# A change to a kernel

A Trainium2 kernel in raw Bass. Each change is traced through the code before it is run; then its result is given, and at the end why.

## The inputs

From the reference program:

~~~python
D_MODEL = 1024
BATCH = 1
SEQ = 512
DEPTH = 2
ATTN_HEADS = 8
ATTN_HEAD_DIM = 64
ATTN_WIDTH = ATTN_HEADS * ATTN_HEAD_DIM
IDX_HEADS = 4
IDX_HEAD_DIM = 64
MAX_TOPK = 256
Q_BLOCK = 128
HGRN_HEADS = 4
HGRN_KEY_DIM = 128
HGRN_VAL_DIM = 128
HGRN_F_WIDTH = HGRN_HEADS * HGRN_KEY_DIM
HGRN_WIDTH = HGRN_HEADS * HGRN_VAL_DIM
HGRN_CHUNK = 64
D_FF = -(-8 * D_MODEL // (3 * 256)) * 256
ROPE_THETA = 10000.0
EPS = 1e-6
IN_WIDTHS = (ATTN_WIDTH, ATTN_WIDTH, ATTN_WIDTH,
             IDX_HEADS * IDX_HEAD_DIM, IDX_HEAD_DIM, IDX_HEADS,
             HGRN_F_WIDTH, HGRN_F_WIDTH, HGRN_WIDTH, HGRN_WIDTH,
             D_MODEL, D_MODEL)
D_IN = sum(IN_WIDTHS)
DEPTH_2 = 1
N_META = 16
GRID_W = 64
HEAD_DIM = 64
A_HEADS = 8
A_KV_HEADS = 2
A_GROUP = A_HEADS // A_KV_HEADS
A_WIDTH = A_HEADS * HEAD_DIM
A_KV_WIDTH = A_KV_HEADS * HEAD_DIM
B_HEADS = 4
B_VDIM = 2 * HEAD_DIM
B_WIDTH = B_HEADS * B_VDIM
MIX_WIDTH = A_WIDTH + B_WIDTH
_drawn_inputs = setup_inputs
def setup_inputs(seed=0):
    out = dict(first_inputs(seed))
    for name, value in second_inputs(seed + 1).items():
        if name != "x":
            out[name + "_2"] = value
    return out
def setup_inputs(seed=0):
    import zlib
    import numpy as np
    out = dict(_drawn_inputs(seed))
    spreads = {}
    factors = {'norm_mix': 4.128,
     'norm_ffn': 3.59,
     'q_norm': 8.0,
     'k_norm': 8.0,
     'hgrn_norm': 8.0,
     'hgrn_lower_bound': 4.838,
     'a_q_norm_g_2': 8.0,
     'a_k_norm_g_2': 8.0,
     'b_lambda_q2_2': 21.706,
     'b_lambda_k2_2': 64.0,
     'meta_tokens_2': 3.763,
     'b_q_norm_g_2': 8.0,
     'b_k_norm_g_2': 8.0,
     'b_lambda_q1_2': 5.399,
     'b_lambda_k1_2': 8.0,
     'b_subln_g_2': 8.0,
     'ffn_norm_g_2': 8.0}
    for name, (base, spread) in spreads.items():
        noise = np.random.default_rng([zlib.crc32(name.encode()), seed]).standard_normal(out[name].shape)
        drawn = base * np.exp(spread * noise) if base else spread * noise
        out[name] = __import__('jax').numpy.asarray(drawn.astype(out[name].dtype))
    for name, factor in factors.items():
        out[name] = (out[name] * factor).astype(out[name].dtype)
    return out
~~~

## The kernel

This version passes the check below. Parts that the changes do not touch are left out, as marked.

~~~python
from contextlib import ExitStack
import numpy as np
import concourse.bass as bass
from concourse import mybir
F32 = mybir.dt.float32
F32R = mybir.dt.float32r
I32 = mybir.dt.int32
ACT = mybir.ActivationFunctionType
ALU = mybir.AluOpType
AX = mybir.AxisListType
P = 128
D = 1024
T = 512
KT = D // P
TB = T // P
LAYERS = 2
# ... lines 17 to 22 left out
AH, AD = 8, 64
# ... lines 24 to 30 left out
NKEYS = [P * (b + 1) for b in range(TB)]
# ... lines 32 to 35 left out
C_INV = C_MASK + LEVELS * 64
# ... lines 37 to 43 left out
L2 = LAYERS
GRID = 64
R2_NAMES = ("qa0", "qa1", "qa2", "qa3", "qb0", "qb1", "qb2", "qb3", "ka0", "kb0", "kb1", "kb2", "kb3", "mk")
C2_COSA, C2_SINA, C2_COSB, C2_SINB = (TM * i for i in range(4))
C2_W = 4 * TM
R0, Q0 = 11 * LAYERS, 8 * LAYERS
# ... lines 50 to 66 left out
def weight_plan():
    chunks, tiles, ready, midway = [], [], {}, [0]
    def tile(name, bank, chunk_end=True):
# ... lines 70 to 72 left out
    def first_mixer(l):
        for i, n in enumerate(("ik", "iq0", "iq1", "q0", "q1", "q2", "q3", "k0", "k1", "k2", "k3")):
# ... lines 75 to 95 left out
    def second_mixer(l):
        for i, n in enumerate(R2_NAMES[:-1]):
# ... lines 98 to 108 left out
    for l in range(LAYERS + 1):
# ... lines 110 to 128 left out
    bank = dict(tiles)
    seq, before, last, used = {}, {}, {}, [0] * NB
    for n, b in tiles:
        before[n], last[b] = last.get(b), n
        seq[n] = used[b]
        used[b] += not counted_apart(n[1])
# ... lines 135 to 141 stand in the diff
LAG = 2
LAM_INIT = 0.8 - 0.6
def turns_before(u):
# ... lines 145 to 150 left out
def program(nc, wst, xin, pos, cst, vec, cst2, meta, gates, out):
    chunks, index, ready, bankof, seq, before = weight_plan()
    ctx = ExitStack()
    with ctx:
        origin = -(-nc.sbuf_base // 32) * 32
        def sbt(name, kb, *dims, dt=F32):
            shape = [P, *dims]
            return nc.alloc_sbuf_tensor_at(name, shape, dt, offset=origin + int(kb * 1024))
        x_sb = sbt("x_sb", 0, KT, T)
# ... lines 160 to 169 left out
        WK = 107.25
# ... lines 171 to 184 left out
        p_sb = [sbt("p_sb0", WK + 73, 4, T), sbt("p_sb1", WK + 48, 4, T)]
# ... lines 186 to 227 left out
        posi = sbt("posi", WK, T, dt=I32)
        ang, kk, rr, rc = (sbt(f"ang{i}", WK + 2 + 2 * i, T) for i in range(4))
        ps = ctx.enter_context(nc.psum_tensor("ps", [P, 8 * 512], F32))
        def bank(b, lo=0, n=512):
            return ps[:, 512 * b + lo:512 * b + lo + n]
# ... lines 233 to 235 left out
        ones, ident, block, causal = (kc[:, P * i:P * i + P] for i in range(4))
        inv = kc[:, C_INV:C_INV + 1]
# ... lines 238 to 248 left out
        pos_dma = sem("pos_dma")
        x_dma = [sem(f"x_dma{i}") for i in range(4)]
        tab_done = sem("tab_done")
        x_new = sem("x_new")
# ... lines 253 to 274 left out
        t_ready = [sem("t_ready0"), sem("t_ready1")]
        t_taken = [sem("t_taken0"), sem("t_taken1")]
# ... lines 277 to 318 left out
        out_dma = sem("out_dma")
# ... lines 320 to 351 left out
        def taken(eng, name):
            l, n = name
            if n.startswith(("wo", "dn")):
# ... lines 355 to 357 left out
                else:
                    eng.wait_ge(x_new, 8 * (2 * l + (kind == "dn")) + i + 1)
            elif n.startswith("ph"):
                eng.wait_ge(stage_used, 8 * l + int(n[2:]) + 1)
            elif n[0] == "g" and n[1].isdigit():
                eng.wait_ge(gs_ready, FT * l + int(n[1:]) + 1)
            elif n.startswith("u"):
# ... lines 365 to 369 left out
            def step(ins):
                n[0] += 1
                ins.then_inc(s, 1)
                return n[0]
            def after(k):
                eng.wait_ge(s, k)
            return step, after
        @blk.sync
        def _(eng):
            xt = xin.rearrange("(k p) t -> p k t", p=P)
            for i in range(4):
                eng.dma_start(x_sb[:, 2 * i:2 * i + 2, :], xt[:, 2 * i:2 * i + 2, :]).then_inc(x_dma[i], 16)
# ... lines 382 to 387 left out
                for s in range(WSLOTS):
                    eng.wait_ge(w_used, r * WSLOTS + (s + 1 - WSLOTS))
                    load(r * WSLOTS + s, s)
# ... lines 391 to 399 stand in the diff
            def split(c, s, landed):
                eng.wait_ge(w_dma[s], landed)
                eng.sem_inc(w_seen, 1)
                for i, part in enumerate((slice(0, 512), slice(512, 1024))):
# ... lines 404 to 406 left out
                    eng.tensor_tensor(w_lo[s][:, part], w_raw[s][:, part], w_hi[s][:, part].bitcast(F32), ALU.subtract)\
# ... lines 408 to 422 left out
            def splits(lo, hi):
# ... lines 424 to 427 left out
                    with eng.Fori(first, last) as r:
                        for s in range(WSLOTS):
                            split(r * WSLOTS + s, s, r * 16 + 16)
# ... lines 431 to 438 stand in the diff
            between = index[(L2, "wo2")]
            splits(done, between)
            softmax_weights()
# ... lines 442 to 444 left out
        def _(eng):
# ... lines 446 to 448 left out
            eng.dma_start(posi[:, :], pos.to_broadcast([P, T])).then_inc(pos_dma, 16)
            lbv = [small[:, 64 + 4 * i:68 + 4 * i] for i in range(8)]
            def tables():
# ... lines 452 to 457 left out
                eng.activation(sin_t[:, :], rr[:, :], ACT.Sin).then_inc(tab_done, 1)
# ... lines 459 to 465 left out
            def square(n, j, half=None):
# ... lines 467 to 469 left out
                elif half == 0:
                    eng.wait_ge(x_half, n // 2)
                else:
                    eng.wait_ge(x_new, 8 * (n - 1) + j + 1)
# ... lines 474 to 477 left out
                eng.activation(dst[:, cols], x_sb[:, j, cols], ACT.Square).then_inc(sq_ready, 1)
# ... lines 479 to 485 left out
            def normalise(n):
                square(n, 7, 0)
                for half, cols in enumerate(HALVES):
# ... lines 489 to 496 left out
            def scaled_top(n, j):
                if n == 2 * L2 + 1:
                    eng.wait_ge(w_used, index[(L2, "wo7")] + 1)
                else:
                    eng.wait_ge(x_new, 8 * (n - 1) + j + 1)
                g = V_NORM + 8 * n + j
                eng.activation(h_hi[:, j, :], x_sb[:, j, :], ACT.Copy, scale=vecs[:, g:g + 1]).then_inc(hi_ready, 1)
# ... lines 504 to 542 left out
            for l in range(LAYERS):
# ... lines 544 to 546 left out
                for r, n in enumerate(("ik", "iq0", "iq1")):
# ... lines 548 to 576 left out
                for u in range(12):
                    nk = NKEYS[1 + u // 4]
# ... lines 579 to 595 left out
                def results(p):
                    eng.wait_ge(y_ready, 4 * l + p + 1)
                    eng.activation(ya[:, p, :], bank(6), ACT.Copy).then_inc(y_taken, 1)
                def exps(p, lo, hi):
                    eng.wait_ge(negm_ready, 4 * l + p + 1)
                    for n in range(lo, hi):
                        b, i = n // 2, n % 2
                        x = p_sb[i][:, b, 0:NKEYS[b]]
                        eng.activation(x, x, ACT.Exp, scale=AD ** -0.5, bias=small[:, 8 + n:9 + n],
                                       accum_out=small[:, 32 + n:33 + n]).then_inc(p_exp, 1)
                def turned(p):
                    for b in range(TB):
                        eng.wait_ge(t_ready[0], 16 * l + 4 * p + b + 1)
# ... lines 609 to 615 stand in the diff
                    free(eng.activation(hq_sb[:, i, :] if i < 4 else hg_sb[:, i - 4, :], acc(n), ACT.Copy), n)
                exps(0, 0, 6)
                filled(0)
                exps(0, 6, 8)
                filled(1)
                for p in range(PAIRS_1):
                    turned(p)
                    if p + 1 < PAIRS_1:
# ... lines 624 to 626 left out
                        results(p)
                        filled(2 * p + 3)
                eng.wait_ge(s_ready, 32 * (l + 1))
# ... lines 630 to 636 stand in the diff
                if l:
                    for h in range(HH):
# ... lines 639 to 644 stand in the diff
                eng.activation(fl, fl, ACT.Exp, scale=-1.0).then_inc(prep_a, 1)
                hql = hq_sb[:, :, :].rearrange("p a b -> p (a b)")
                eng.activation(hql, hql, ACT.Silu).then_inc(hq_ready, 1)
# ... lines 648 to 681 left out
                for h in range(HH):
# ... lines 683 to 687 left out
                    if h == HH - 1:
                        eng.wait_ge(w_used, index[(l, "gate15")] + 1)
# ... lines 690 to 706 left out
                def fetch(i):
# ... lines 708 to 710 left out
                    elif i == 0:
# ... lines 712 to 730 left out
                if l == LAYERS - 1:
                    eng.wait_ge(yh_ready, 4 * LAYERS)
# ... lines 733 to 836 left out
        def _(eng):
# ... lines 838 to 847 left out
            def norm(n, between={}):
                g = V_NORM + 8 * n
                for half, cols in enumerate(HALVES):
                    eng.wait_ge(rstd_ready, rstd_before(n) + half + 1)
                    done = tiles_before(n) + 8 * half
                    for j in range(KT + 1):
                        if j < KT:
                            if j >= 2:
                                eng.wait_ge(h_ready, done + j - 1)
                            eng.scalar_tensor_tensor(htb[j % 2][:, cols], x_sb[:, j, cols], vecs[:, g + j:g + j + 1],
                                                     rstd[:, cols], ALU.mult, ALU.mult).then_inc(ht_ready, 1)
                        if j:
                            i = j - 1
                            eng.wait_ge(hi_ready, done + i + 1)
                            eng.tensor_tensor(h_lo[:, i, cols], htb[i % 2][:, cols], h_hi[:, i, cols].bitcast(F32),
                                              ALU.subtract).then_inc(h_ready, 1)
                        if half == 0 and j in between:
                            between[j]()
            def scaled_rest(n, j):
                g = V_NORM + 8 * n + j
# ... lines 868 to 873 stand in the diff
                after(step(eng.tensor_tensor(lbv[0], b0, b1, ALU.max)))
                after(step(eng.tensor_tensor(lbv[1], b0, lbv[0], ALU.subtract)))
                eng.tensor_tensor(lbv[2], b1, lbv[0], ALU.subtract).then_inc(tab_done, 1)
                eng.wait_ge(tab_done, 3)
                after(step(eng.tensor_tensor(lbv[3], lbv[1], lbv[2], ALU.add)))
# ... lines 879 to 881 left out
                after(step(eng.tensor_tensor(lbv[3], lbv[1], lbv[2], ALU.add)))
                after(step(eng.tensor_tensor(lbv[3], lbv[3], lbv[1], ALU.subtract)))
                after(step(eng.tensor_scalar(lbv[5], lbv[3], -1.0, 1.0, ALU.mult, ALU.add)))
                after(step(eng.tensor_scalar(lbv[7], lbv[3], 0.0, NEG, ALU.is_le, ALU.mult)))
# ... lines 886 to 903 stand in the diff
                after(step(eng.tensor_scalar(kk[:, :], rc[:, :], float(np.pi), float(-2 * np.pi), ALU.is_gt, ALU.mult)))
                after(step(eng.tensor_tensor(rc[:, :], rc[:, :], kk[:, :], ALU.add)))
                eng.tensor_scalar(rc[:, :], rc[:, :], float(np.pi), float(-np.pi), ALU.min, ALU.max).then_inc(tab_done, 1)
                eng.wait_ge(tab_done, 8)
            def add_square(n, j):
                done = sums_before(n)
                eng.wait_ge(sq_ready, squares_before(n) + j + 1)
                if j >= 2:
                    eng.wait_ge(sum_done, done + j - 1)
                eng.tensor_tensor(ssum[:, :], ssum[:, :], sqb[j % 2][:, :], ALU.add).then_inc(sum_done, 1)
            def residual(l, kind, i, half=None):
                a = acc((l, f"{kind}{i}" + ("b" if half else "")))
                if half is None:
                    eng.tensor_tensor(x_sb[:, i, :], x_sb[:, i, :], a, ALU.add).then_inc(x_new, 1)
                else:
                    x = x_sb[:, i, HALVES[half]]
                    eng.tensor_tensor(x, x, a[:, 0:HALF], ALU.add).then_inc(x_new if half else x_half, 1)
            def add_residual(n, l, kind):
                behind = kind == "wo"
                for i in range(KT):
                    if i == KT - 1 and not behind and l < L2:
                        add_square(n + 1, i - 1)
# ... lines 926 to 931 left out
                    if i >= 2 and (behind or l < L2 and i < KT - 1):
                        add_square(n + 1, i - 1)
# ... lines 934 to 940 left out
            def ffn(l):
                chunk0 = index[(l, "g0")]
                eng.wait_ge(rstd_ready, rstd_before(2 * l + 1) + 1)
                def tile(r, s):
# ... lines 945 to 955 left out
                    eng.tensor_tensor(a_lo[:, i, :].rearrange("p o t -> p (o t)"), ft[s][:, :],
                                      a_hi[:, i, :].rearrange("p o t -> p (o t)").bitcast(F32), ALU.subtract)\
# ... lines 958 to 961 left out
            def meta_norm():
# ... lines 963 to 971 left out
                eng.tensor_tensor(hm_lo[:, :, :], sqm[:, :, :], hm_hi[:, :, :].bitcast(F32), ALU.subtract)\
                   .then_inc(hm_ready, 1)
                eng.wait_ge(lam_exp, 1)
                after(step(eng.tensor_tensor(small[:, 52:53], small[:, 50:51], small[:, 51:52], ALU.subtract)))
                after(step(eng.tensor_scalar(small[:, 52:53], small[:, 52:53], -1.0, -LAM_INIT, ALU.mult, ALU.add)))
                after(step(eng.tensor_scalar(small[:, 53:54], vecs[:, V_SUB:V_SUB + 1], 1.0 - LAM_INIT, None, ALU.mult)))
            def rope_2(r):
# ... lines 979 to 1000 left out
                after(step(eng.tensor_tensor(rt3[:, 0:w], rt3[:, 0:w], rt4[:, 0:w], ALU.add)))
# ... lines 1002 to 1005 left out
                elif n[0] == "k":
# ... lines 1007 to 1024 left out
            def difference(t):
# ... lines 1026 to 1030 left out
                eng.scalar_tensor_tensor(x[:, 2 * b, :], x[:, 2 * b, :], small[:, 32 + c:33 + c], x[:, 2 * b + 1, :],
                                         ALU.mult, ALU.add).then_inc(wb_ready, 1)
# ... lines 1033 to 1042 left out
            def result_lower(u):
                eng.wait_ge(ysp_hi, 8 * L2 + u + 1)
                eng.tensor_tensor(h_lo[:, u, :], bank(7) if u < PAIRS_A else osb2[:, :], h_hi[:, u, :].bitcast(F32),
                                  ALU.subtract).then_inc(ysp_lo, 1)
            def result_scaled(h):
                eng.wait_ge(ors2_ready, h + 1)
                eng.scalar_tensor_tensor(osb2[:, :], osb2[:, :], small[:, 53:54], ors2[:, :], ALU.mult, ALU.mult)\
                   .then_inc(yb_ready, 1)
            for l in range(LAYERS):
# ... lines 1052 to 1059 stand in the diff
                def rope(r):
                    i = r - 3
                    dst = iqk[:, r, :] if r < 3 else q_sb[:, i, :] if i < 4 else k_sb[:, i - 4, :]
                    name = (l, ("ik", "iq0", "iq1")[r] if r < 3 else f"q{i}" if i < 4 else f"k{i - 4}")
# ... lines 1064 to 1080 left out
                    if r < 3:
                        rows = slice(0, AD if r == 0 else P)
                        eng.tensor_tensor(dst[rows, :], rt1[rows, :], rt2[rows, :], ALU.add).then_inc(rope_done, 1)
                    else:
                        after(step(eng.tensor_tensor(rt1[:, :], rt1[:, :], rt2[:, :], ALU.add)))
# ... lines 1086 to 1093 left out
                for u in range(12):
                    b, h = 1 + u // 4, u % 4
                    nk = NKEYS[b]
# ... lines 1097 to 1100 left out
                    else:
                        eng.wait_ge(relu_used, 12 * l + u)
                        ins = eng.scalar_tensor_tensor(score[:, b - 1, 0:nk], relu_t[u % 2][:, 0:nk], w,
                                                       score[:, b - 1, 0:nk], ALU.mult, ALU.add)
                    ins.then_inc(relu_used, 1)
                eng.wait_ge(relu_used, 12 * (l + 1))
                for b in (1, 2, 3):
                    dg = score[:, b - 1, b * P:(b + 1) * P]
                    last[b] = step(eng.tensor_tensor(dg, dg, causal, ALU.add))
                m8 = {b: small[:, 32 + 8 * (b - 1):40 + 8 * (b - 1)] for b in (1, 2, 3)}
                for i in range(8):
                    for _ in range(2):
                        for b in (1, 2, 3):
                            after(last[b])
                            last[b] = step(eng.max(m8[b], score[:, b - 1, 0:NKEYS[b]]))
                        for b in (1, 2, 3):
                            after(last[b])
                            s = score[:, b - 1, 0:NKEYS[b]]
                            last[b] = step(eng.match_replace(s, m8[b], s, MARK))
                    rope(3 + i)
                for b in (1, 2, 3):
                    after(last[b])
                    k = step(eng.tensor_scalar(bias_t[:, BOFF[b]:BOFF[b] + NKEYS[b]], score[:, b - 1, 0:NKEYS[b]],
                                               -2.0e38, NEG, ALU.is_gt, ALU.mult))
                after(k)
                for p in range(PAIRS_1):
                    if p:
                        eng.wait_ge(t_ready[0], 16 * l + 4 * p)
                    for n in range(8):
                        b, i = n // 2, n % 2
                        nk = NKEYS[b]
                        eng.wait_ge(s_ready, 32 * l + 8 * p + n + 1)
                        eng.tensor_tensor_reduce(p_sb[i][:, b, 0:nk], bank(SCORE_BANKS[b % 2][i], 0, nk),
                                                 bias_t[:, BOFF[b]:BOFF[b] + nk], 1.0, MARK,
                                                 ALU.add, ALU.max, small[:, n:n + 1]).then_inc(s_taken, 1)
# ... lines 1136 to 1139 left out
                    for n in range(8):
                        b, i = n // 2, n % 2
                        x = p_sb[i][:, b, 0:NKEYS[b]]
                        eng.tensor_scalar(x, x, small[:, 40 + n:41 + n], None, ALU.mult).then_inc(p_norm, 1)
                    for b in range(TB):
                        eng.wait_ge(t_ready[1], 16 * l + 4 * p + b + 1)
# ... lines 1146 to 1160 stand in the diff
                    for h in range(HH):
                        k = step(eng.scalar_tensor_tensor(b_sb[:, h, :], f_sb[:, h, :], lbv[6][:, h:h + 1],
                                                          b_sb[:, h, :], ALU.subtract, ALU.max, reverse0=True))
                    after(k)
                    k = step(eng.tensor_tensor(xf[0], bf, xf[1], ALU.subtract))
                else:
                    k = step(eng.tensor_scalar(xf[0], xf[1], -1.0, None, ALU.mult))
                eng.tensor_tensor(fl, fl, xf[1], ALU.add).then_inc(prep_v, 1)
                after(k)
                for h in range(HH):
                    for t in range(TB):
                        cols = slice(t * P, (t + 1) * P)
                        kb = step(eng.tensor_tensor_scan(b_sb[:, h, cols], ones, xl[0][:, h, cols], 0.0,
                                                         ALU.mult, ALU.add))
                eng.wait_ge(prep_a, 3 * l + 3)
                if l:
                    for h in range(HH):
                        kb = step(eng.tensor_scalar(f_sb[:, h, :], f_sb[:, h, :], lbv[5][:, h:h + 1], None,
                                                    ALU.mult))
                eng.tensor_copy(small[:, 112:113], small[:, 126:127]).then_inc(keys_ready, 1)
                after(kb)
# ... lines 1182 to 1186 left out
                def exponent(j):
# ... lines 1188 to 1190 left out
                    if j <= LEVELS:
# ... lines 1192 to 1194 left out
                        step(eng.tensor_tensor(xa, ref, ba, ALU.subtract))
                        eng.tensor_tensor(xb, bb, ref, ALU.subtract).then_inc(lvd, 1)
                    elif j == 9:
                        b3 = bf.rearrange("p (n t) -> p n t", t=P)
                        tot = b3[:, :, P - 1:P].to_broadcast([P, 16, P])
                        eng.tensor_tensor(x.rearrange("p (n t) -> p n t", t=P), tot, b3, ALU.subtract)\
# ... lines 1201 to 1212 left out
                for i in range(LEVELS + 1):
                    exponent(i + 2)
                    eng.wait_ge(lv_mm, 8 * l + i + 1)
                    if i == 0:
                        m = ident.bitcast(I32)
                        for n in range(16):
                            ins = eng.copy_predicated(af[:, n * P:(n + 1) * P], m, ps[:, 1024 + n * P:1024 + (n + 1) * P])
                            if n < 15:
                                step(ins)
                    else:
                        w = 1 << (i - 1)
                        eng.wait_ge(lv_taken, 8 * l + i)
                        o = af.rearrange("p (n s w) -> p n s w", s=2, w=w)[:, :, 1, :]\
# ... lines 1226 to 1240 left out
                def lower_y(i):
                    eng.wait_ge(ysp_hi, 8 * l + i + 1)
                    src = ya[:, i, :] if i < 4 else yh[:, i - 4, :]
                    eng.tensor_tensor(h_lo[:, i, :], src, h_hi[:, i, :].bitcast(F32), ALU.subtract).then_inc(ysp_lo, 1)
# ... lines 1245 to 1256 left out
                for i in range(KT):
# ... lines 1258 to 1265 left out
                    eng.tensor_tensor(mt[i % 2][:, :], mt1[:, :], mt2[:, :], ALU.add).then_inc(m_ready, 1)
                    eng.wait_ge(m_top, 8 * l + i + 1)
                    eng.tensor_tensor(m_lo[:, i, :], mt[i % 2][:, :], m_hi[:, i, :].bitcast(F32), ALU.subtract)\
# ... lines 1269 to 1271 left out
                if l == LAYERS - 1:
# ... lines 1273 to 1299 left out
        def _(eng):
# ... lines 1301 to 1304 left out
            def product(o, w_h, w_l, x_h, x_l, first, final, tokens_stationary=False):
                terms = ((w_l, x_h), (w_h, x_l), (w_h, x_h))
                for i, (w, x) in enumerate(terms):
# ... lines 1308 to 1314 left out
            def chunk(name):
                c = index[name]
                eng.wait_ge(w_ready, 2 * c + 2)
                return c
            def half_chunk(name):
                c = index[name]
                eng.wait_ge(w_ready, 2 * c + 1)
                return c
            def gemm(name, x_h=h_hi, x_l=h_lo):
                c = half_chunk(name)
                o = begin(name)
                for k in range(KT):
                    if k == KT // 2:
                        chunk(name)
                    m = product(o, *weights(c, k), x_h[:, k, :], x_l[:, k, :], k == 0, k == KT - 1)
                m.then_inc(w_used, 1)
            def gemm_first(names, n):
                cs = [chunk(x) for x in names]
                os = [begin(x) for x in names]
                for half, cols in enumerate(HALVES):
                    for k in range(KT):
                        if half == 0 and k == 4:
                            mean_square(n, 1)
                        eng.wait_ge(h_ready, tiles_before(n) + 8 * half + k + 1)
                        for c, o in zip(cs, os):
                            m = product(o[:, cols], *weights(c, k), h_hi[:, k, cols], h_lo[:, k, cols],
                                        k == 0, k == KT - 1)
                            if half and k == KT - 1:
                                m.then_inc(w_used, 1)
            def gemm_tokens(l, n, then=None):
                for c4 in range(4):
                    c = half_chunk((l, f"{n}{c4}"))
                    for t in range(TB):
# ... lines 1348 to 1357 left out
                        elif c4 == 3:
# ... lines 1359 to 1378 left out
            def wide(l, i, r):
                for n in "gu":
                    name = (l, f"{n}{i}")
                    c, b = index[name], bankof[name]
# ... lines 1383 to 1392 left out
            def ffn(l):
# ... lines 1394 to 1403 left out
                for n in ("g1", "u1"):
                    gemm((l, n))
# ... lines 1406 to 1408 left out
                for i in range(2 + (FT - 2) // 6 * 6, FT):
                    gemm((l, f"g{i}"))
                    gemm((l, f"u{i}"))
                for n in range(KT - len(tail(l, "dn"))):
                    o = begin((l, f"dn{n}"))
                    for k in range(FT):
# ... lines 1415 to 1417 left out
                        elif i % 8 == 4:
# ... lines 1419 to 1424 left out
                        elif k == FT - 1:
                            m.then_inc(acc_ready, 1)
                    if n == 0 and l == LAYERS - 1:
                        meta_sums()
                for n in tail(l, "dn"):
                    for half, cols in enumerate(HALVES):
                        o = begin((l, f"dn{n}" + ("b" if half else "")))[:, 0:HALF]
                        for k in range(FT):
                            i = n * FT + k
                            c = index[(l, f"dn{i // 8}")] if half else chunk((l, f"dn{i // 8}"))
# ... lines 1435 to 1439 left out
                        if not half:
                            m.then_inc(acc_ready, 1)
            for l in range(LAYERS):
# ... lines 1443 to 1453 stand in the diff
                    if i >= 2:
                        eng.wait_ge(rrs_ready, 8 * l + i - 1)
                    eng.matmul(bank(6 + i % 2), block, rsq[i % 2][:, :], start=True, stop=True).then_inc(rms_ready, 1)
                gemm((l, "q1"))
                eng.wait_ge(iw_ready, l + 1)
                rows = slice(AD, AD + IH)
                for t in range(TB):
                    m = eng.transpose(bank(6, IH * t, IH), iwt[rows, t * P:(t + 1) * P], ident[rows, rows])
                m.then_inc(iwt_ready, 1)
                gemm((l, "q2"))
# ... lines 1464 to 1466 left out
                for u in range(12):
# ... lines 1468 to 1471 left out
                    eng.matmul(bank(6 + u % 2, 0, NKEYS[b]), iqk[rows, 1 + h // 2, b * P:(b + 1) * P],
                               iqk[rows, 0, 0:NKEYS[b]], start=True, stop=True).then_inc(is_ready, 1)
                gemm((l, "q3"))
                eng.wait_ge(relu_ready, 12 * (l + 1))
                for i in range(4):
                    gemm((l, f"k{i}"))
                    head_sums(3 + i)
                gemm_tokens(l, "v", lambda c4: head_sums(7 + c4))
                def scores(p):
                    for n in range(8):
# ... lines 1482 to 1487 stand in the diff
                        rows = slice(64 * i, 64 * i + 64)
                        eng.matmul(bank(SCORE_BANKS[b % 2][i], 0, NKEYS[b]), q_sb[rows, p, b * P:(b + 1) * P],
                                   k_sb[rows, p, 0:NKEYS[b]], start=True, stop=True).then_inc(s_ready, 1)
                for i in range(4):
                    gemm((l, f"f{i}"))
                eng.wait_ge(rope_done, 11 * (l + 1))
                eng.wait_ge(rrs_ready, 8 * (l + 1))
                def values(p):
                    for i in range(2):
                        eng.wait_ge(t_taken[i], 16 * l + 4 * p + 4)
                    if p:
                        eng.wait_ge(y_taken, 4 * l + p)
                    for kb in range(TB):
                        for i in range(2):
                            h, rows = 2 * p + i, slice(64 * i, 64 * i + 64)
                            m = eng.matmul(ps[rows, 512 * 6 + kb * P:512 * 7], v_sb[:, kb, h * AD:(h + 1) * AD],
                                           pt_sb[i][:, kb, kb * P:T], start=kb == 0, stop=kb == TB - 1)
                    m.then_inc(y_ready, 1)
                def transposes(p):
# ... lines 1507 to 1516 stand in the diff
                scores(0)
                fill(0)
                fill(1)
                for p in range(PAIRS_1):
                    transposes(p)
                    if p + 1 < PAIRS_1:
                        scores(p + 1)
                        fill(2 * p + 2)
                        values(p)
                        fill(2 * p + 3)
                eng.wait_ge(s_taken, 32 * (l + 1))
                gemm_tokens(l, "hv", lambda c4: None if c4 else values(PAIRS_1 - 1))
                def level(i):
                    if i == 0:
                        eng.wait_ge(keys_ready, l + 1)
                        eng.wait_ge(hq_ready, l + 1)
                        taken(eng, (l, "hv2"))
                        taken(eng, (l, "hv3"))
                        for t in t_taken:
# ... lines 1536 to 1552 left out
                def gate_step(i):
                    for g in GATE_STEPS[i]:
                        gemm((l, f"gate{g}"))
# ... lines 1556 to 1566 left out
                for h in range(HH):
# ... lines 1568 to 1570 left out
                    for n, (a, b) in enumerate(pairs):
# ... lines 1572 to 1582 left out
                    for b in range(TB):
                        for a in range(b + 1):
                            vt = hv_sb[:, a, h * P:(h + 1) * P]
                            mat = a_sb[:, h, b * P:(b + 1) * P] if a == b else \
                                cross[h % 2][:, pairs.index((a, b)) * P:(pairs.index((a, b)) + 1) * P]
# ... lines 1588 to 1590 left out
                for i in range(KT):
# ... lines 1592 to 1594 left out
                    for half, n in enumerate(("pa", "ph")):
                        o = begin((l, f"{n}{i}"))
                        for k in range(4):
                            kk = 4 * half + k
                            eng.wait_ge(ysp_lo, 8 * l + kk + 1)
                            m = product(o, *weights(c, kk), h_hi[:, kk, :], h_lo[:, kk, :], k == 0, k == 3)
# ... lines 1601 to 1609 left out
                for i in range(2, KT):
                    gemm((l, f"wo{i}"), m_hi, m_lo)
                eng.wait_ge(ors_ready, 4 * (l + 1))
                ffn(l)
            gemm_first([(L2, f"qa{i}") for i in range(4)], 2 * L2)
            def meta_keys(i, name):
                c = index[name]
# ... lines 1617 to 1627 left out
            for i in range(4):
                gemm((L2, f"qb{i}"))
                for r in ((0, 1), (2, 3), (4,), (5,))[i]:
                    head_sums_2(r)
            for i, n in enumerate(R2_NAMES[8:13]):
# ... lines 1633 to 1643 left out
            for t in range(TB):
# ... lines 1645 to 1649 left out
                elif t == 2:
                    eng.wait_ge(kmt_ready, 1)
                    for j in range(5):
                        m = eng.transpose(bank(5, META * j, META), kmt[0:META, j * P:(j + 1) * P],
                                          ident[0:META, 0:META])
# ... lines 1655 to 1661 left out
            for c4 in range(4):
                c = chunk((L2, f"vb{c4}"))
                for t in range(TB + 1):
# ... lines 1665 to 1676 left out
                    elif c4 == 3:
# ... lines 1678 to 1694 left out
            def transposes(t):
# ... lines 1696 to 1700 left out
                for i in range(2):
# ... lines 1702 to 1707 left out
                    for kb in range(TB):
                        m = eng.transpose(bank(4 + i, kb * P, P), pe[u % 2][:, row, at + kb * P:at + (kb + 1) * P], ident)
                    m.then_inc(t2_ready[i], 1)
            def transposes_meta(u):
                if u > PAIRS_A:
                    eng.wait_ge(ors2_ready, u - PAIRS_A)
                elif u:
# ... lines 1715 to 1717 left out
                for b in range(TB):
                    at = 2 * b * TM + T
                    m = eng.transpose(bank(6, b * P, P)[0:w, :], flat[:, at:at + w], ident)
                m.then_inc(tm_ready, 1)
            def values(u):
# ... lines 1723 to 1729 left out
                elif u <= PAIRS_A:
# ... lines 1731 to 1733 left out
                if u < PAIRS_A:
                    rows = [slice(64 * i, 64 * i + 64) for i in range(2)]
                    for kb in range(TB):
                        for i in range(2):
                            eng.matmul(ps[rows[i], 512 * 7:512 * 8], va_sb[:, kb, rows[i]], pt2[i][:, kb, :],
                                       start=kb == 0, stop=False)
# ... lines 1740 to 1742 left out
                else:
                    cols = slice((u - PAIRS_A) * P, (u - PAIRS_A + 1) * P)
                    for kb in range(TB):
                        eng.matmul(bank(7), vb_sb[:, kb, cols], pt2[0][:, kb, :], start=kb == 0, stop=False)
# ... lines 1747 to 1775 left out
            for i in range(4, KT):
                gemm((L2, f"wo{i}"))
# ... lines 1778 to 1781 left out
PAIRS = np.arange(AD) // 2 + AD // 2 * (np.arange(AD) % 2)
A_ORDER = np.arange(AH * AD).reshape(2, 4, AD).transpose(1, 0, 2).reshape(-1)
def weight_stream(w_in, w_pa, w_ph, w_out, w_ffn_in, w_ffn_out, w_in_2, w_out_2, w_gate_2, w_up_2, w_down_2):
    chunks = weight_plan()[0]
    out = np.zeros((len(chunks), P, 1024), np.float32)
    off = dict(q=0, k=512, v=1024, iq=1536, ik=1792, iw=1856, hq=1860, f=2372, hv=2884, hg=3396, gate=3908,
               qa=0, ka=512, va=640, qb=768, kb=1280, vb=1792)
    for c, (l, name) in enumerate(chunks):
# ... lines 1790 to 1792 left out
        if kind == "ik":
            out[c].reshape(P, KT, P)[:, :, 0:AD + IH] = \
                tiles_of(w, np.concatenate([1792 + PAIRS, 1856 + np.arange(IH)])).reshape(P, KT, AD + IH)
        elif kind in ("q", "k", "iq"):
            out[c] = tiles_of(w, off[kind] + P * n + np.concatenate([PAIRS, AD + PAIRS]))
        elif kind == "qa":
            out[c] = tiles_of(w[:, A_ORDER], cols)
        elif kind in ("v", "hv", "vb"):
            out[c] = tiles_of(w[2 * P * n:2 * P * (n + 1)], slice(off[kind], off[kind] + 512))
        elif kind in off:
            out[c] = tiles_of(w, slice(off[kind] + P * n, off[kind] + P * (n + 1)))
        elif kind == "pr":
            both = np.concatenate([w_pa[l], w_ph[l]], axis=0)
            out[c] = tiles_of(both, cols)
        elif kind == "wo":
            rows = np.concatenate([A_ORDER, np.arange(512, 1024)]) if l == L2 else np.arange(1024)
            out[c] = tiles_of((w_out[l] if l < L2 else w_out_2[0])[rows], cols)
        elif kind == "g":
            out[c] = tiles_of(w_ffn_in[l] if l < L2 else w_gate_2[0], cols)
        elif kind == "u":
            w = w_ffn_in[l][:, DFF:] if l < L2 else w_up_2[0]
            out[c] = tiles_of(w, cols)
        elif kind == "dn":
# ... lines 1816 to 1820 left out
def constants():
    c = np.zeros((P, C_W), np.float32)
    i = np.arange(P)
# ... lines 1824 to 1826 left out
    c[:, C_CAUSAL:C_CAUSAL + P] = np.where(i[None] <= i[:, None], 0, NEG)
    for j in range(LEVELS):
        w = 1 << j
        t = np.arange(64)
# ... lines 1831 to 1833 left out
    inv = (10000.0 ** (-np.arange(0, AD, 2, dtype=np.float64) / AD)).astype(np.float32)
    c[:, C_INV] = inv[i % AD // 2]
    c[:, C_SIGN] = np.where(i % 2 == 0, -1, 1)
    return c
def constants_2():
    c = np.zeros((P, C2_W), np.float32)
    i = np.arange(P)
    t = np.arange(T, dtype=np.float32)
    def inverse(n):
        return (10000.0 ** (-np.arange(0, n, 2, dtype=np.float64) / n)).astype(np.float32)
    rows, cols = np.floor(t / GRID).astype(np.float32), (np.arange(T) % GRID).astype(np.float32)
    axial = np.concatenate([rows[:, None] * inverse(AD // 2), cols[:, None] * inverse(AD // 2)], axis=1)
    axial = np.concatenate([axial, np.zeros((META, AD // 2), np.float32)], axis=0)
    line = np.concatenate([t + META, np.arange(META, dtype=np.float32)])[:, None] * inverse(AD)
    for at, ang in ((C2_COSA, axial), (C2_COSB, line)):
        a = ang.astype(np.float32).astype(np.float64)[:, i % AD // 2].T
        c[:, at:at + TM], c[:, at + TM:at + 2 * TM] = np.cos(a), np.sin(a) * np.where(i % 2 == 0, -1, 1)[:, None]
    return c
def vectors(norm_mix, norm_ffn, q_norm, k_norm, hgrn_norm, lower, attn_norm_2, ffn_norm_2, aq, ak, bq, bk,
            sub, lq1, lk1, lq2, lk2):
    v = np.zeros((P, V_W), np.float32)
    i = np.arange(P)
    pair, swap = PAIRS[i % AD], PAIRS[(i ^ 1) % AD]
    norms = [g[l] for l in range(L2) for g in (norm_mix, norm_ffn)] + [attn_norm_2[0], ffn_norm_2[0]]
    for n, g in enumerate(norms):
# ... lines 1859 to 1867 left out
    for n, g in enumerate((lq1, lk1, lq2, lk2)):
        v[0:64, V_LAM + n] = g[0]
    return v
def arrays_of(i):
    meta = np.ascontiguousarray(i["meta_tokens_2"].T.reshape(KT, P, META).transpose(1, 0, 2).reshape(P, -1))
# ... lines 1873 to 1893 left out
~~~

## The check

Each version is built for the chip and then run in the instruction-level simulator with its race detector on. The run must end, and the outputs must be finite and agree with the reference within bounds. A version can fail by a data race, a semaphore race, a deadlock, NaN or inf, wrong values, a read of memory that it has not written, or a refusal by the build. The simulator fills memory that was never written with NaN and refuses most reads of bytes that still belong to an earlier tile. The race detector takes semaphore waits and drains, with what follows from them, as order. Queue order serves between TensorE's matmuls and transposes, except in the row-tile case below; on another engine it does not order a compute instruction's write after an earlier compute instruction's read, whatever the distance. It also counts as data races, when nothing orders them, two engines on one PSUM bank and 32-partition quadrant, reads included; two matmuls from different row tiles of one tiling mode into one bank and quadrant; and two Pool instructions in which different Q7 cores both read or both write the same 16 partitions, the cores being counted from each operand's start partition. A wait on an engine's compute instruction covers its earlier compute instructions. Most reads of SBUF or PSUM bytes last written under another tensor's name are refused, padding included.

## Change 1, to the kernel above

~~~diff
--- before.py
+++ after.py
@@ -135,7 +135,8 @@
     index = {n: i for i, n in enumerate(chunks)}
     return chunks, index, ready, bank, seq, before
 PAIRS_1 = AH // 2
-SCORE_BANKS = ((1, 2), (3, 7))
+SCORE_BANKS = ((3, 7), (1, 2))
+TURN_BANKS = ((4, 5), (1, 2))
 UNITS = 8
 PAIRS_A = 4
 STEPS = TB * UNITS
@@ -391,9 +392,10 @@
             for c in range(rounds * WSLOTS, len(chunks)):
                 eng.wait_ge(w_used, c - WSLOTS + 1)
                 load(c, c % WSLOTS)
-            eng.wait_ge(x_new, 16 * (LAYERS + 1))
-            eng.dma_start(out.rearrange("(k p) t -> p k t", p=P), x_sb[:, :, :]).then_inc(out_dma, 16)
-            eng.wait_ge(out_dma, 16)
+            for i in range(KT):
+                eng.wait_ge(x_new, 16 * LAYERS + KT + i + 1)
+                eng.dma_start(out[i * P:(i + 1) * P, :], x_sb[:, i, :]).then_inc(out_dma, 16)
+            eng.wait_ge(out_dma, 16 * KT)
         @blk.gpsimd
         def _(eng):
             rounds = len(chunks) // WSLOTS
@@ -431,8 +433,8 @@
                 for c in range(max(lo, first * WSLOTS, last * WSLOTS), hi):
                     split(c, c % WSLOTS, 16 * (c // WSLOTS + 1))
             done = 0
-            for n in range(2, 2 * L2 + 1, 2):
-                ahead = index[(n // 2, "ik" if n < 2 * L2 else "qa0")] + 4
+            for n in range(0, 2 * L2 + 1, 2):
+                ahead = index[(n // 2, "ik" if n < 2 * L2 else "qa0")] + (4 if n else 2)
                 splits(done, ahead)
                 eng.wait_ge(h_ready, tiles_before(n) + 16)
                 done = ahead
@@ -609,7 +611,7 @@
                         if p and b == 0:
                             eng.wait_ge(y_ready, 4 * l + p)
                         eng.activation(pt_sb[0][:, 0:b + 1, b * P:(b + 1) * P],
-                                       bank(4, 0, NKEYS[b]).rearrange("p (k q) -> p k q", q=P),
+                                       bank(TURN_BANKS[b % 2][0], 0, NKEYS[b]).rearrange("p (k q) -> p k q", q=P),
                                        ACT.Copy).then_inc(t_taken[0], 1)
                 def filled(i):
                     n = (l, f"hq{i}" if i < 4 else f"hg{i - 4}")
@@ -630,7 +632,6 @@
                 fl = f_sb[:, :, :].rearrange("p a b -> p (a b)")
                 xf = [x[:, :, :].rearrange("p a b -> p (a b)") for x in xl]
                 eng.activation(xf[0], fl, ACT.Exp, scale=-1.0).then_inc(prep_a, 1)
-                results(PAIRS_1 - 1)
                 taken(eng, (l, "hg2"))
                 taken(eng, (l, "hg3"))
                 eng.wait_ge(prep_v, 2 * l + 1)
@@ -639,6 +640,7 @@
                         k = step(eng.activation(b_sb[:, h, :], xl[0][:, h, :], ACT.Ln,
                                                 scale=lbv[3][:, h:h + 1], bias=small[:, 126:127]))
                 eng.activation(xf[1], xf[0], ACT.Ln, bias=small[:, 126:127]).then_inc(prep_a, 1)
+                results(PAIRS_1 - 1)
                 for t in range(TB):
                     free(eng.activation(hv_sb[:, t, :], acc((l, f"hv{t}")), ACT.Copy), (l, f"hv{t}"))
                 eng.wait_ge(prep_v, 2 * l + 2)
@@ -868,6 +870,20 @@
                 eng.wait_ge(hi_ready, tiles_before(n) + j + 1)
                 eng.scalar_tensor_tensor(h_lo[:, j, :], x_sb[:, j, :], vecs[:, g:g + 1], h_hi[:, j, :].bitcast(F32),
                                          ALU.mult, ALU.subtract).then_inc(h_ready, 1)
+            def angles():
+                eng.wait_ge(pos_dma, 16)
+                after(step(eng.tensor_copy(ang[:, :], posi[:, :])))
+                after(step(eng.tensor_scalar(ang[:, :], ang[:, :], inv, None, ALU.mult)))
+                magic = 1.5 * 2.0 ** 23
+                after(step(eng.tensor_scalar(kk[:, :], ang[:, :], float(1 / (2 * np.pi)), magic, ALU.mult, ALU.add)))
+                after(step(eng.tensor_scalar(kk[:, :], kk[:, :], magic, None, ALU.subtract)))
+            def reduced_angles():
+                c1 = 6.28125
+                c2 = float(np.floor((2 * np.pi - c1) * 2 ** 17) / 2 ** 17)
+                c3 = float(2 * np.pi - c1 - c2)
+                for j, c in enumerate((c1, c2, c3)):
+                    after(step(eng.scalar_tensor_tensor(rr[:, :], kk[:, :], -c, rr[:, :] if j else ang[:, :],
+                                                        ALU.mult, ALU.add)))
             def tables():
                 lbv = [small[:, 64 + 4 * i:68 + 4 * i] for i in range(8)]
                 b0, b1 = vecs[:, V_LB:V_LB + 4], vecs[:, V_LB + 4:V_LB + 8]
@@ -886,18 +902,6 @@
                 eng.tensor_scalar(lbv[6], lbv[3], 2.0 ** -60, None, ALU.max).then_inc(tab_done, 1)
                 eng.wait_ge(tab_done, 5)
                 after(step(eng.tensor_tensor(lbv[6], lbv[6], lbv[7], ALU.add)))
-                eng.wait_ge(pos_dma, 16)
-                after(step(eng.tensor_copy(ang[:, :], posi[:, :])))
-                after(step(eng.tensor_scalar(ang[:, :], ang[:, :], inv, None, ALU.mult)))
-                magic = 1.5 * 2.0 ** 23
-                after(step(eng.tensor_scalar(kk[:, :], ang[:, :], float(1 / (2 * np.pi)), magic, ALU.mult, ALU.add)))
-                after(step(eng.tensor_scalar(kk[:, :], kk[:, :], magic, None, ALU.subtract)))
-                c1 = 6.28125
-                c2 = float(np.floor((2 * np.pi - c1) * 2 ** 17) / 2 ** 17)
-                c3 = float(2 * np.pi - c1 - c2)
-                for j, c in enumerate((c1, c2, c3)):
-                    after(step(eng.scalar_tensor_tensor(rr[:, :] if j else rr[:, :], kk[:, :], -c,
-                                                        rr[:, :] if j else ang[:, :], ALU.mult, ALU.add)))
                 after(step(eng.tensor_scalar(rr[:, :], rr[:, :], float(np.pi), float(-np.pi), ALU.min, ALU.max)))
                 after(step(eng.tensor_scalar(rc[:, :], rr[:, :], float(np.pi / 2), None, ALU.add)))
                 after(step(eng.tensor_scalar(rr[:, :], rr[:, :], kc[:, C_SIGN:C_SIGN + 1], None, ALU.mult)))
@@ -1052,8 +1056,12 @@
                 if l:
                     step(eng.tensor_copy(bias_t[:, 0:P], causal))
                 else:
-                    for j in range(1, KT - 1):
+                    for j in range(1, 4):
                         add_square(0, j)
+                    angles()
+                    for j in range(4, KT - 1):
+                        add_square(0, j)
+                    reduced_angles()
                 norm(2 * l, second_half(l - 1) if l else {})
                 if l == 0:
                     tables()
@@ -1146,15 +1154,15 @@
                         if p and b == 0:
                             eng.wait_ge(y_ready, 4 * l + p)
                         eng.tensor_copy(pt_sb[1][:, 0:b + 1, b * P:(b + 1) * P],
-                                        bank(5, 0, NKEYS[b]).rearrange("p (k q) -> p k q", q=P)).then_inc(t_taken[1], 1)
+                                        bank(TURN_BANKS[b % 2][1], 0, NKEYS[b]).rearrange("p (k q) -> p k q", q=P)).then_inc(t_taken[1], 1)
                 fl = f_sb[:, :, :].rearrange("p a b -> p (a b)")
                 xf = [x[:, :, :].rearrange("p a b -> p (a b)") for x in xl]
                 bf = b_sb[:, :, :].rearrange("p a b -> p (a b)")
                 af = a_sb[:, :, :].rearrange("p a b -> p (a b)")
                 qf = hq_sb[:, :, :].rearrange("p a b -> p (a b)")
-                step(eng.memset(af, 0.0))
                 eng.wait_ge(prep_a, 3 * l + 1)
                 eng.tensor_scalar(xf[0], xf[0], BIG, None, ALU.min).then_inc(prep_v, 1)
+                step(eng.memset(af, 0.0))
                 eng.wait_ge(prep_a, 3 * l + 2)
                 after(step(eng.scalar_tensor_tensor(xf[1], fl, -1.0, xf[1], ALU.mult, ALU.max)))
                 if l:
@@ -1443,11 +1451,12 @@
                 if l == 0:
                     eng.wait_ge(in_dma, 32)
                     mean_square(0, 0)
-                    gemm_first([(l, "ik")], 0)
-                    for n in ("iq0", "iq1", "q0"):
+                    gemm_first([(l, "ik"), (l, "iq0")], 0)
+                    for n in ("iq1", "q0"):
                         gemm((l, n))
                 else:
-                    gemm_first([(l, n) for n in ("ik", "iq0", "iq1", "q0")], 2 * l)
+                    gemm_first([(l, n) for n in ("ik", "iq0", "iq1")], 2 * l)
+                    gemm((l, "q0"))
                 def head_sums(r):
                     i = r - 3
                     eng.wait_ge(rsq_ready, 8 * l + i + 1)
@@ -1482,6 +1491,9 @@
                         b, i = n // 2, n % 2
                         if i == 0 and 8 * p + 2 * b >= 4:
                             eng.wait_ge(s_taken, 32 * l + 8 * p + 2 * b - 2)
+                            if b == 1:
+                                for t in t_taken:
+                                    eng.wait_ge(t, 16 * l + 4 * p)
                         elif i == 0 and b == 0:
                             for x in ("f3", "v2", "v3"):
                                 taken(eng, (l, x))
@@ -1507,10 +1519,12 @@
                     for n in range(8):
                         b, i = n // 2, n % 2
                         eng.wait_ge(p_norm, 32 * l + 8 * p + n + 1)
-                        if 4 * p + b:
-                            eng.wait_ge(t_taken[i], 16 * l + 4 * p + b)
+                        if b >= 2:
+                            eng.wait_ge(t_taken[i], 16 * l + 4 * p + b - 1)
+                        elif p and b == 0:
+                            eng.wait_ge(t_taken[i], 16 * l + 4 * p - 1)
                         for kb in range(b + 1):
-                            m = eng.transpose(bank(4 + i, kb * P, P), p_sb[i][:, b, kb * P:(kb + 1) * P], ident)
+                            m = eng.transpose(bank(TURN_BANKS[b % 2][i], kb * P, P), p_sb[i][:, b, kb * P:(kb + 1) * P], ident)
                         m.then_inc(t_ready[i], 1)
                 def fill(i):
                     gemm((l, f"hq{i}" if i < 4 else f"hg{i - 4}"))
~~~

### Trace

1. Hunks in order.
 - `SCORE_BANKS` becomes ((3,7),(1,2)). New `TURN_BANKS` ((4,5),(1,2)) puts odd-b turns in PSUM banks 1 and 2.
 - The output DMA is split in eight, touching `x_new` and `out_dma`.
 - The Pool split loop gains n=0 with `ahead` = index+2.
 - ACT `turned` reads `TURN_BANKS[b % 2][0]`.
 - ACT `results(PAIRS_1 - 1)` moves behind the Ln that writes xf[1] (bank 6, `ya`).
 - `angles` and `reduced_angles` are cut out of `tables` (posi, ang, kk, rr, kc).
 - DVE runs them among the layer-0 `add_square` calls, before `norm(0)`.
 - DVE's turn copy uses `TURN_BANKS[b % 2][1]`, and the memset of `af` moves down.
 - `gemm_first` takes two names in layer 0 and three in layer 1.
 - `scores` gets a `t_taken` wait at b==1.
 - `transposes` gets new waits and banks.

2. Score banks within `scores`. For p=0, b=0 waits for f3, v2 and v3 taken before any score is written, and b=1 follows on the same queue. For p=1, b=0 waits s_taken 32l+6: pair 0's n=0..5, so b=2 in (3,7) has been read. For b=1 the wait is 32l+8, so b=3 in (1,2) has been read. b=2 waits 32l+10 and b=3 waits 32l+12, each covering the block two back. Do scores(1) b=1 hit turns still unread in banks 1 and 2? `eng.wait_ge(t, 16 * l + 4 * p)` asks for all four turns of pair 0 on both engines. Closed for scores against turns.

3. `transposes(p)`. b=0 with p=1 waits 16l+3: pair 0's turn b=2, the last user of banks 4 and 5. b=2 waits 4p+1 and b=3 waits 4p+2, each the turn two back. b=1 has no `t_taken` wait and writes banks 1 and 2. Its last readers there are the reduces of scores b=3, all issued by DVE before the first `p_norm` of the pair, and PE waits `p_norm` 32l+8p+3 or higher. A wait on that DVE instruction covers the earlier reduces. The preceding pair's b=3 turn is covered by the scores wait of step 2. Closed.

4. Can the new scores wait deadlock? scores(p+1) comes after transposes(p) on PE. ACT runs turned(p) before the exps of p+1, and DVE runs its turn copies before the reduces of p+1. Both need t_ready, which PE has already issued, and y_ready of values(p-1), also earlier on PE. No cycle.

5. The end of the pairs: who follows turn b=3 of pair 3 in banks 1 and 2? After transposes(3) the `if p + 1 < PAIRS_1` body is skipped. PE then runs `eng.wait_ge(s_taken, 32 * (l + 1))` and `gemm_tokens(l, "hv", lambda c4: None if c4 else values(PAIRS_1 - 1))`. That s_taken value was already implied by p_norm, and it says nothing of the turn copies. Which banks do the hv tiles hold? The bank table of `weight_plan` is left out, so other lines must tell.

6. `level(0)` feeds `copy_predicated(..., ps[:, 1024 + n * P:...])` for n=0..15: columns 1024 to 3071, which are banks 2, 3, 4 and 5. Before it PE waits `taken(eng, (l, "hv2"))`, `taken(eng, (l, "hv3"))` and every `t_taken`. In the passing code turns held banks 4 and 5, which the `t_taken` waits free. The two hv waits then free banks 2 and 3. The wait on s_taken just before hv agrees: hv takes over score banks. So an hv tile lies in bank 2, and hv1 in bank 1 is likely as well.

7. Does anything hold the hv write to bank 2 until DVE has copied turn b=3, i=1, out of bank 2? The reader is `eng.tensor_copy(pt_sb[1]..., bank(TURN_BANKS[b % 2][1], ...)).then_inc(t_taken[1], 1)`, reaching 16l+16. PE's only waits for that value are in values(3) and `level(0)`. values(3) is the callback of c4=0. Where `then` is called is left out, but the fragment `elif c4 == 3:` sits in the token loop, and a callback run before the first matmuls would be the same as a plain call ahead of `gemm_tokens`. If it follows the token loop, all four hv tiles have been started by then.

8. Other candidate orders. `half_chunk` waits w_ready, which Pool raises from weight DMAs, not from turn copies. `begin` is left out; if it follows `before`, it waits for an earlier planned tile in the bank, and turns are not shown as planned tiles: their taken counts live in `t_taken`. ACT's last fill, `filled(7)`, is issued at p=2, before turned(3), so a taken hg3 does not cover it either. Nothing printed orders the copy before the hv matmul. The PSUM page of the Trainium skill says the hardware does not arbitrate: TensorE writing while VectorE reads one bank and quadrant is a collision, even at other columns. The old turns in banks 4 and 5 never met hv, so the old s_taken wait was enough.

9. Moved `angles`. It waits only `pos_dma`, then reads `inv`, a column of kc. Who orders the kc load? PE's `eng.wait_ge(in_dma, 32)` reached DVE formerly through rstd_ready in `norm(0)`; now the read precedes that. `add_square` waits sq_ready, and ACT's squares read only x_sb. A direct wait may stand in the left-out DVE opening lines 838 to 847, so this is a second possible unordered access, left open. The rr and kk steps are chained with `after`, and tables continues on rr in order.

10. Output DMAs: the waits run from 41 to 48, and the old single wait was 16*3=48, so the last matches. Each slice i waits for its own residual, counted in order. The only wait on `out_dma` is the full 128. Closed.

11. Pool: splits(0, 2) gives chunks ik and iq0, exactly the two that layer 0's `gemm_first` waits for. h_ready 16 then needs PE, ACT and DVE but no further chunk, so there is no cycle. Layer 1 uses three of four prepared chunks. The head of `splits` is left out.

12. `results(3)` later on ACT: y_ready comes from values(3) on PE, which does not wait for hv to be freed. hv frees follow results on ACT, so level(0)'s taken waits also cover bank 6. The Ln before it needs prep_v 2l+1, which DVE raises after its turn copies; no cycle. The memset of `af` only moves later, and a later `after` still covers it by count. Closed.

13. Weighing: deadlock and count suspicions closed. The fault met is hv's first matmuls writing banks 1 and 2 while ACT and DVE may still be copying pair 3's odd turns, with no wait between them. It rests on hv's banks as inferred from `level(0)`. The early kc read is a second possibility of the same kind. The forecast is a data race.

Verdict before the run: it fails with a data race (chance of passing: 17 in 100).

### Result

The version failed with a data race.

~~~text
PsumBankConflict: PSUM bank conflict (core 0): Activation READ(ps) and the earlier PE WRITE(ps) both use PSUM bank 1, partitions 0-31, and nothing orders them: the earlier instruction is PE instruction #872 and engine Activation is only synchronized with PE instructions through #856.
Prior Instruction I-6615 :  PE Matmult out=[dt.float32@ps_set+512:[[4096, 128], [1, 512]]] in=[dt.float32r@w_hi3_67_set+512:[[1024, 128], [1, 512]], dt.float32r@h_hi_50_set+640:[[4096, 128], [1, 128]]] start_tensor_calc=False stop_tensor_calc=False tile_size=(128, 128) tile_position=(0, 0) 
Current Instruction I-1345 : ACT Activation wait:S[t_ready0]>=16 out=[dt.float32@pt_sb0_106_set+384:[[2048, 128], [512, 4], [1, 128]]] in=[dt.float32@ps_set+512:[[4096, 128], [1, 512]], 0, 1, 0] func=ActivationFunctionType.Copy  update:S[t_taken0]++1
~~~

## Trying a fix

Steps 7 and 8 found this. The earlier PE WRITE to bank 1 is an hv matmul (`h_hi` stationary); the later Activation READ, waiting `t_ready0` >= 16, is `turned(3)`, b=3. PE must wait for both `t_taken` counts before `gemm_tokens`; bank 2 has the same gap.

~~~diff
--- before.py
+++ after.py
@@ -1540,4 +1540,6 @@
                         fill(2 * p + 3)
                 eng.wait_ge(s_taken, 32 * (l + 1))
+                for t in t_taken:
+                    eng.wait_ge(t, 16 * (l + 1))
                 gemm_tokens(l, "hv", lambda c4: None if c4 else values(PAIRS_1 - 1))
                 def level(i):
~~~

Each turn engine adds 16 per layer, so 16 * (l + 1) covers pair 3's last copies out of banks 1 and 2. Those copies need only transposes, `values(2)` and `fill(7)`, all earlier on PE, so no cycle arises. The early `inv` read precedes the reported point in the run and drew no message. Left risk: a hidden fault in the moved `results`, the layer-1 order or the split output. Chance of passing: 85 in 100.

The patched version passed the check.

The run confirms that the two `t_taken` waits close the reported conflict and end in no deadlock; the patched version was not run on a chip. The patch cures the fault. It gives up overlap between the copies and `hv` tiles outside banks 1 and 2; that bank 2 is an `hv` bank rests on left-out lines. "Need only" is too narrow: ACT's copies also queue behind `exps(3, ...)`, which wait for DVE's `negm_ready`.

## Why change 1 failed

The rule comes from the message and the Trainium skill's PSUM page: two engines on one bank and quadrant need order. Before the change all turns used banks 4 and 5, protected by the `t_taken` waits in `transposes` and, for pair 3's last turns, by those of `values(3)` and `level(0)`. The page reports an error and wrong reads on collision, and `hv` would also overwrite unread data, so results on a chip can be wrong (not run).

The trace in hindsight. Steps 5 to 8 decided it and hold. Steps 6 to 8 rested on left-out lines: the bank table, `begin`, and the place of the callback. The message settles the main guess, the bank of an `hv` tile. The trace worked mainly with DVE and bank 2; the reported pair is ACT and bank 1, which step 13 also included. The second possible fault, step 9's early read of `inv`, stands unchanged in the patched version, which passed, so the simulator finds an order for it there; the lines giving that order are not printed.

To carry over. When a transient PSUM tile is moved to other banks, list the next accesses to those banks by another engine, above all the next writer after the loop's last trip. Check that each is ordered after the new reader, by its own waits or through others, and not only after the banks' former reader.
